# A change to a kernel

A Trainium2 kernel in raw Bass for eight cores. Each change is traced through the code before it is run; then its result is given, and at the end why.

## The inputs

From the reference program:

~~~python
D_MODEL = 1024
BATCH = 8
SEQ = 2048
DEPTH = 1
DEC_BATCH = 128
DEC_SEQ = 8
MIX_WIDTH = D_MODEL
GLA_WIDTH = MIX_WIDTH // 2
CONV_CH = MIX_WIDTH - GLA_WIDTH
GLA_HEADS = 4
GLA_DV = GLA_WIDTH // GLA_HEADS
GLA_DK = GLA_DV // 2
GLA_KW = GLA_HEADS * GLA_DK
GATE_RANK = 16
GATE_NORM = 16.0
GLA_CHUNK = 16
CONV_K = 3
D_FF = 4 * D_MODEL
N_MOD = 6
EPS = 1e-6
IN_SIZES = (GLA_KW, GLA_KW, GLA_WIDTH, GATE_RANK, GLA_WIDTH, CONV_CH, CONV_CH, CONV_CH)
D_IN_PROJ = 2 * GLA_KW + 2 * GLA_WIDTH + GATE_RANK + 3 * CONV_CH
def setup_inputs(seed: int = 0) -> dict:
    key = jax.random.key(seed)
    ks = jax.random.split(key, 24)
    nrm = lambda k, s, sc: jax.random.normal(k, s, jnp.float32) * sc
    return {
        "x_prompt": nrm(ks[0], (BATCH, SEQ, D_MODEL), 1.0),
        "x_sample": nrm(ks[1], (DEC_BATCH, DEC_SEQ, D_MODEL), 1.0),
        "state_gla": nrm(ks[2], (DEPTH, DEC_BATCH, GLA_HEADS, GLA_DK, GLA_DV), 0.3),
        "state_conv": nrm(ks[3], (DEPTH, DEC_BATCH, CONV_K - 1, CONV_CH), 1.0),
        "c_prompt": nrm(ks[4], (BATCH, D_MODEL), 1.0),
        "c_sample": nrm(ks[5], (DEC_BATCH, D_MODEL), 1.0),
        "w_ada": nrm(ks[6], (DEPTH, D_MODEL, N_MOD * D_MODEL), 0.5 * D_MODEL ** -0.5),
        "b_ada": nrm(ks[7], (DEPTH, N_MOD * D_MODEL), 0.02),
        "norm1_g": 1.0 + nrm(ks[8], (DEPTH, D_MODEL), 0.02),
        "w_in": nrm(ks[9], (DEPTH, D_MODEL, D_IN_PROJ), D_MODEL ** -0.5),
        "w_gate_up": nrm(ks[10], (DEPTH, GATE_RANK, GLA_KW), GATE_RANK ** -0.5),
        "b_gate": nrm(ks[11], (DEPTH, GLA_KW), 0.02),
        "gla_norm_g": 1.0 + nrm(ks[12], (DEPTH, GLA_WIDTH), 0.02),
        "w_conv": nrm(ks[13], (DEPTH, CONV_K, CONV_CH), CONV_K ** -0.5),
        "w_out": nrm(ks[14], (DEPTH, MIX_WIDTH, D_MODEL), MIX_WIDTH ** -0.5),
        "norm2_g": 1.0 + nrm(ks[15], (DEPTH, D_MODEL), 0.02),
        "w_up": nrm(ks[16], (DEPTH, D_MODEL, D_FF), D_MODEL ** -0.5),
        "w_down": nrm(ks[17], (DEPTH, D_FF, D_MODEL), D_FF ** -0.5),
        "final_g": 1.0 + nrm(ks[18], (D_MODEL,), 0.02),
    }
~~~

## The kernel

This version passes the check below. Parts that the changes do not touch are left out, as marked.

~~~python
from contextlib import ExitStack
import numpy as np
import ml_dtypes
import concourse.bass as bass
import concourse.mybir as mybir
from concourse.bass_utils import run_bass_kernel_spmd
F32 = mybir.dt.float32
BF16 = mybir.dt.bfloat16
AF = mybir.ActivationFunctionType
ALU = mybir.AluOpType
EPS = 1e-6
NCORES = 8
D = 1024
DIN = 3088
DFF = 4096
NE = 8
ESZ = DFF // NE
NT = 17
LAST = NT - 1
NX = 5
NB = 4
SPOS = 9
LAG = 3
NBLK = 9
NU = NBLK * NE
DT = NT + 4
VECS = (1, 0, 2, 4, 3, 5)
VEC_SLOT = {0: 0, 1: 1, 3: 2, 4: 3}
ADA_SLOT = (0, 1, 2, 0, 1, 2, 1, 2, 0, 1, 2, 0)
ADA_USE = [ADA_SLOT[:j + 1].count(ADA_SLOT[j]) for j in range(12)]
MOD_AT = {6: 6, 7: 7, 8: 9, 9: 8, 10: 10, 12: 11}
def V(apobj, dims):
    return bass.AP(apobj.tensor, apobj.offset, [list(apobj.ap[0])] + [list(d) for d in dims])
C_BG, C_WC, C_NG, C_GG, C_BA, C_EP, C_ES, C_SMT = 0, 2, 14, 30, 34, 82, 210, 338
NCF = 354
CB_ID, CB_MP, CB_MS, CB_SP, CB_SS = 0, 128, 256, 384, 640
NCB = 896
# ... lines 38 to 54 left out
def row_of(i):
    return i if i < SPOS else i - 1
def block_tiles(b):
    return [j for j in (2 * b, 2 * b + 1) if j < NT]
SEL_IN = {5: (10, 0), 6: (10, 1), 7: (11, 0), 8: (11, 1)}
def evac_after(u):
    d = u - LAG
    return d // NE if d >= 0 and d % NE == NE - 1 else None
def norms_in(u):
    b, e = u // NE, u % NE
    first, second = (2, 6) if b else (6, 7)
    if e in (first, second) and b + 1 < NBLK:
        j = 2 * (b + 1) + (e == second)
        if j < NT:
            return [NT + j]
    return []
def x_slot(n):
    return n if n < 7 else (n - 7) % NX
def x_use(n):
    return len([m for m in range(n + 1) if x_slot(m) == x_slot(n)])
def late_outs(k):
    return {5: (0, 1, None), 6: (2, 3, 4)}.get(k, (k - 2 if k > 6 else None, None, None))
def pe_order():
    yield "bT", 0
    yield "bT", 1
    yield "mod", 0
    yield "bT", 2
    yield "bT", 3
    for j in (1, 2, 3):
        yield "mod", j
    yield "bgz", 0
    yield "v", 0
    yield "bgu", 0
    yield "bgu", 1
    for j in (1, 2, 3):
        yield "v", j
    for m in range(4):
        yield "bqk", m
    yield "r", 0
    yield "r", 1
    yield "att", 0
    yield "r", 2
# ... lines 97 to 187 left out
            for n in norms_in(u):
                if n < DT:
                    yield "T", n
        if u in SEL_IN:
            yield "sel", SEL_IN[u]
        yield "down", u - LAG
def block_size(u):
    return 128 * len(block_tiles(u // NE))
def fills_of(u):
    return 4 * block_size(u) // 512
BANK = {"gz": 0, "gu": 0, "mod": 0, "v": 1, "oT": 1, "C": 2, "r": 3,
        "att": 4, "o": 4, "qk": 5, "kT": 5, "kv": 5, "B": 6, "T": 7, "H": 7}
UPS = (0, 1, 6, 7)
FIRST = (2, 3, 6, 7, 0)
def bank_uses():
    used, fills = {}, [0] * 8
    ring = [0]
    ring_first = [0]
    def use(key, bank):
        fills[bank] += 1
        used[key] = (bank, fills[bank])
    def next_up():
        ring[0] += 1
        return UPS[(ring[0] - 1) % 4]
    for what, i in pe_order():
        if what in ("bgz", "bgu", "bqk", "bH", "bC", "bB") or (what in ("v", "r") and i < NB) or (what == "mod" and i in (4, 5)):
            use((what, i), FIRST[ring_first[0] % 5])
            ring_first[0] += 1
        elif what == "mod" and i < 4:
            use(("mod", i), (0, 2, 3, 0)[i])
        elif what == "bT":
            if i == NB - 1:
                for q in range(4):
                    use(("bT", q), 4 + q)
        elif what == "T":
            bank = 7 if i != NT else 2
# ... lines 224 to 247 left out
def build_program():
    nc = bass.Bass("TRN2", target_bir_lowering=False)
    def din(name, shape, dt=F32):
        return nc.dram_tensor(name, list(shape), dt, kind="ExternalInput").ap()
    def dout(name, shape):
        return nc.dram_tensor(name, list(shape), F32, kind="ExternalOutput").ap()
# ... lines 254 to 258 left out
    w_ada = din("w_ada", [12, 128, 4096])
    b_row = din("b_ada_row", [1, 6 * D])
    w_vgd = din("w_in_vg", [128, 8 * 528])
# ... lines 262 to 275 left out
    x1d = nc.dram_tensor("x1_spill", [NT * 128, D], F32, kind="Internal").ap()
    U = bank_uses()
    with ExitStack() as es:
        E = es.enter_context
        def sb(name, shape, dt=F32):
            return E(nc.sbuf_tensor(name, list(shape), dt))
        def sem(name):
            return E(nc.semaphore(name))
        wmix = sb("wmix", [128, 4224 + 5 * 4096 + 8192], BF16)
        wpre = sb("wpre", [128, 6 * 4096], BF16)
        late = sb("late", [128, 4096])
        w_vg = wmix[:, 0:4224].rearrange("p (k n) -> p k n", k=8)
# ... lines 288 to 302 left out
        cst_f = sb("cst_f", [128, NCF])
# ... lines 304 to 307 left out
        modT = sb("modT", [128, 4, 8, 17])
        G = [sb("G_p", [128, D]), sb("G_s", [128, D])]
        modc = [sb(f"modc{i}", [18, 512]) for i in range(2)]
# ... lines 311 to 345 left out
        hTb = h2b.rearrange("p (k t) -> p k t", k=8)
# ... lines 347 to 360 left out
        def flat(t):
            return t[:, :, :].rearrange("p a b -> p (a b)")
        aT = [flat(hT[0]), flat(hT[1]), flat(za).bitcast(BF16), flat(zb).bitcast(BF16), flat(hin).bitcast(BF16)]
        pb = [E(nc.psum_tensor(f"pb{i}", [128, 512], F32)) for i in range(8)]
        pbb = [p[:, :].bitcast(BF16) for p in pb]
        ident_b = cst_b[:, CB_ID:CB_ID + 128]
        in_cst, in_cst2, in_cT, in_brow, in_us = sem("in_cst"), sem("in_cst2"), sem("in_cT"), sem("in_b_row"), sem("in_u_s")
        in_ada = [sem(f"in_ada{i}") for i in range(3)]
        in_vg, in_H, in_C, in_r, in_B, in_qk = [sem(f"in_w_{n}") for n in ("vg", "H", "C", "r", "B", "qk")]
        in_wo = sem("in_w_out")
        in_up = [sem(f"in_up{e}") for e in range(NE)]
        in_dn = [sem(f"in_dn{e}") for e in range(NE)]
        in_x = [sem(f"in_x{i}") for i in range(NX + 2)]
        in_xfirst = [sem(f"in_xfirst{i}") for i in range(NB + 1)]
        out_x = [sem(f"out_x{i}") for i in range(NX + 2)]
        in_sg, in_fg = sem("in_sg"), sem("in_fg")
        out_gs, out_cs, out_cp, out_gp = sem("out_glas"), sem("out_convs"), sem("out_convp"), sem("out_glap")
        full = [sem(f"bank_full{i}") for i in range(8)]
        free = [sem(f"bank_free{i}") for i in range(8)]
        cleared, nbg_neg, c_exp, c_sig, c_silu = [sem(n) for n in ("cleared", "nbg_neg", "c_exp", "c_sig", "c_silu")]
        modpost, qm_clear = sem("modpost"), sem("qm_clear")
# ... lines 382 to 388 left out
        qm_ready, qm_read, km_ready, sg_cast, sg_ready = [sem(n) for n in ("qm_ready", "qm_read", "km_ready", "sg_cast", "sg_ready")]
# ... lines 390 to 396 left out
        CONSTS_IN = 16 * 3
        def mod_bc(slot):
            return V(modT[:, slot, 0, 1:2], [[17, 8], [1, 16], [0, 8]])
        def by_seq(v):
            return v.rearrange("p (k s t) -> p k s t", k=8, s=16)
        def part(i):
            return slice(128 * i, 128 * (i + 1))
        def h_dst(n, kc):
            if n < NB:
                return hTb[:, kc, part(n)]
            if n < NT:
                return hT[n % 2][:, kc, :]
            j = n - NT
            return h2T[(j // 2) % 2][:, kc, (j % 2) * 128:(j % 2 + 1) * 128]
        def v_of(i):
            return v_b4[:, 512 * i:512 * (i + 1)] if i < NB else v_bf[i % 2]
        def sr_of(i):
            return f5[:, 512 * i:512 * (i + 1)] if i < NB else sr[i % 2]
        def er_of(i):
            return flat(hin) if i < NB and i % 2 else er[:, :]
        def mix_of(i, kc):
            return mixTb[:, kc, part(i)] if i < NB else mixT[i % 2][:, kc, :]
        def qin_of(i, hh):
            return qinb[hh][:, :, part(i)] if i < NB else qinz[hh]
        def kin_of(i):
            return kinb[:, :, part(i)] if i < NB else kin
        def eq_last(i, c):
            t = 512 * c + 128 * i + 127
            return eqb[:, t:t + 1] if i < NB else eq[i % 2][:, c, 127:128]
        def gates(i):
            return 1 if i < NB else i - NB + 2
        def qins(i):
            return 2 * (i - NB + 1)
        def conv_no(i):
            return i - NB + 1
        U_SHIFTS = LAST - NB + 1
        def h2_tile(j):
            return h2T[(j // 2) % 2][:, :, (j % 2) * 128:(j % 2 + 1) * 128]
        def transposed(n):
            return in_T[n % 2], 16 * len([m for m in range(DT, n + 1) if m % 2 == n % 2])
        def h2_count(j):
            return len([m for m in range(DT - NT, j + 1) if m != SPOS])
        RELU = {}
        FILLS = [(u, f) for u in range(NU) for f in range(fills_of(u))]
        for u, f in FILLS:
            RELU[u, f] = len(RELU) + 1
        def tensor_program(pe):
            def filled(key):
                pe.wait_ge(full[U[key][0]], U[key][1])
            def emptied(key):
                pe.wait_ge(free[U[key][0]], U[key][1])
            def take(key):
                b, n = U[key]
                if n > 1:
                    pe.wait_ge(free[b], n - 1)
                return b
            def group(b, out, lhsT, rhs, nk, signal=True):
                for kc in range(nk):
                    m = pe.matmul(out, lhsT=lhsT(kc), rhs=rhs(kc), start=(kc == 0), stop=(kc == nk - 1))
                if signal:
                    m.then_inc(full[b], 1)
            def by_feature(key, w, h):
                b = take(key)
                for j in range(4):
                    group(b, pb[b][:, j * 128:(j + 1) * 128], lambda kc: w[:, kc, j * 128:(j + 1) * 128],
                          lambda kc: h[:, kc, :], 8, j == 3)
            for what, i in pe_order():
                if what == "mod":
                    b = take(("mod", i))
                    pe.wait_ge(c_silu, 1)
                    a = ada[ADA_SLOT[i]]
                    pe.wait_ge(in_ada[ADA_SLOT[i]], 16 * ADA_USE[i])
                    if i // 2 in VEC_SLOT:
                        for h in range(4):
                            group(b, pb[b][:, h * 32:h * 32 + 17], lambda kc: a[:, kc, h * 128:(h + 1) * 128],
                                  lambda kc: scT[:, kc, :], 8, h == 3)
                    else:
                        group(b, pb[b][0:17, 0:512], lambda kc: scT[:, kc, :], lambda kc: a[:, kc, :], 8)
                elif what == "sel":
# ... lines 476 to 479 left out
                    esel = cst_f[0:18, C_EP:C_EP + 128] if g == 0 else cst_f[0:18, C_ES:C_ES + 128]
                    pe.matmul(pb[b][:, :], lhsT=esel, rhs=modc[j % 2][:, :], start=True, stop=True).then_inc(full[b], 1)
                elif what == "bT":
                    pe.wait_ge(in_cst, CONSTS_IN)
                    pe.wait_ge(xn_ready, i + 1)
                    for kc in range(8):
                        c0 = (kc % 2) * 512 + i * 128
                        t = pe.transpose(out=pbb[4 + kc // 2][:, c0:c0 + 128], in_=xn[i % 2][:, kc * 128:(kc + 1) * 128], identity=ident_b)
                        if i == NB - 1 and kc % 2:
                            t.then_inc(full[4 + kc // 2], 1)
                    if i < NB - 1:
                        t.then_inc(xn_read, 1)
                elif what == "T":
# ... lines 493 to 495 left out
                    for kc in range(8):
                        t = pe.transpose(out=pbb[b][:, kc * 128:(kc + 1) * 128], in_=xn[i % 2][:, kc * 128:(kc + 1) * 128],
                                         identity=ident_b)
                    t.then_inc(full[b], 1)
                elif what == "gz":
                    b = take(("gz", i))
                    pe.wait_ge(in_vg, 16)
                    if i == SPOS:
                        pe.wait_ge(mod_s, 1)
                    else:
                        emptied(("T", i))
                    group(b, pb[b][0:16, 0:128], lambda kc: w_vg[:, kc, 512:528], lambda kc: hT[i % 2][:, kc, :], 8)
                elif what == "bgz":
                    b = take((what, i))
                    pe.wait_ge(in_vg, 16)
                    for q in range(4):
                        emptied(("bT", q))
                    group(b, pb[b][0:16, :], lambda kc: w_vg[:, kc, 512:528], lambda kc: hTb[:, kc, :], 8)
                elif what == "bgu":
                    b = take((what, i))
                    emptied(("bgz", 0))
                    pe.wait_ge(in_cst, CONSTS_IN)
                    pe.matmul(pb[b][:, :], lhsT=wg_sb[0:16, i * 128:(i + 1) * 128], rhs=gzb, start=True, stop=True).then_inc(full[b], 1)
                elif what in ("bqk", "bH", "bC", "bB"):
                    w, arrived = {"bqk": (w_qk, in_qk), "bH": (w_H, in_H), "bC": (w_C, in_C), "bB": (w_B, in_B)}[what]
# ... lines 521 to 523 left out
                elif what == "H":
                    pe.wait_ge(in_H, 16)
                    by_feature(("H", i), w_H, hT[i % 2])
                elif what == "C":
                    pe.wait_ge(in_C, 16)
                    by_feature(("C", i), w_C, hT[i % 2])
                elif what == "B":
                    pe.wait_ge(in_B, 16)
                    by_feature(("B", i), w_B, hT[i % 2])
                elif what == "qk":
                    pe.wait_ge(in_qk, 16)
                    by_feature(("qk", i), w_qk, hT[i % 2])
                elif what == "gu":
                    b = take(("gu", i))
                    for c in range(2):
                        m = pe.matmul(pb[b][:, 128 + c * 128:256 + c * 128], lhsT=wg_sb[0:16, c * 128:(c + 1) * 128],
                                      rhs=gz_sb, start=True, stop=True)
                    m.then_inc(full[b], 1)
                elif what == "v":
                    b = take(("v", i))
                    group(b, pb[b][:, :], lambda kc: h_dst(i, kc), lambda kc: w_vg[:, kc, 0:512], 8)
                elif what == "r":
                    b = take(("r", i))
                    pe.wait_ge(in_r, 16)
                    group(b, pb[b][:, :], lambda kc: h_dst(i, kc), lambda kc: w_r[:, kc, :], 8)
                elif what == "att":
                    b = take(("kT", i))
                    emptied(("qk", i) if i >= NB else ("bqk", 3))
                    for c in range(2):
                        t = pe.transpose(out=pbb[b][:, c * 128:(c + 1) * 128], in_=kin_of(i)[:, c, :], identity=ident_b)
                    t.then_inc(full[b], 1)
                    b = take(("att", i))
                    if i < NB:
# ... lines 557 to 560 left out
                    for h in range(4):
                        m = pe.matmul(pb[b][:, h * 128:(h + 1) * 128], lhsT=kin_of(i)[:, h // 2, :], rhs=qin_of(i, h % 2)[:, h // 2, :],
                                      start=True, stop=True)
                    m.then_inc(full[b], 1)
                elif what == "o":
                    emptied(("v", i))
                    emptied(("att", i))
                    b = take(("o", i))
                    if i == SPOS:
                        pe.wait_ge(sg_cast, 4)
                    elif row_of(i) > 0:
                        pe.wait_ge(S_cast, row_of(i))
                    for h in range(4):
# ... lines 574 to 577 left out
                        else:
# ... lines 579 to 581 left out
                            if h < 3:
                                m.then_inc(qm_read, 1)
                    m.then_inc(full[b], 1)
                elif what == "kv":
                    emptied(("kT", i))
                    b = take(("kv", i))
                    for h in range(4):
                        c, hh = h // 2, h % 2
                        m = pe.matmul(pb[b][hh * 64:(hh + 1) * 64, c * 128:(c + 1) * 128], lhsT=kin_tok[:, h * 64:(h + 1) * 64],
                                      rhs=v_of(i)[:, h * 128:(h + 1) * 128], start=True, stop=True)
                    m.then_inc(full[b], 1)
                elif what == "kvs":
                    b = take((what, i))
# ... lines 595 to 615 left out
                elif what == "up":
                    b8, e = i // NE, i % NE
                    T = block_size(i)
# ... lines 619 to 635 left out
                elif what == "down":
                    b8, e = i // NE, i % NE
                    T = block_size(i)
# ... lines 639 to 647 left out
                    for u, t, half in parts:
# ... lines 649 to 655 left out
                        if e == NE - 1:
                            m.then_inc(full[b], 1)
        def act_order():
            yield "silu", 0
# ... lines 660 to 686 left out
            yield "oT", 1
            for k in range(NB, NT):
                if k > NB:
                    yield "oT", k - 2
                yield "gz", k
                yield "H", k
                if k == LAST:
                    yield "sq", NT + 1
                if k > NB:
                    yield "kT", k - 1
                yield "gu", k
                yield "v", k
                yield "eqek", k
# ... lines 700 to 712 left out
                    yield "sel", (5, 0)
                    yield "sel", (5, 1)
                yield "r", k
                if k == SPOS + 1:
                    for m in range(4, 8):
                        yield "km", m
                if k == SPOS - 1:
                    yield "sg_cast", 0
                if k + 2 <= NT:
                    yield "sq", k + 2
            yield "oT", LAST - 1
            yield "relu", 0
            yield "kT", LAST
            yield "relu", 1
# ... lines 727 to 741 left out
        def scalar_program(act):
            def filled(key):
                act.wait_ge(full[U[key][0]], U[key][1])
            def emptied(key):
                act.wait_ge(free[U[key][0]], U[key][1])
            fins = 0
            for what, i in act_order():
# ... lines 749 to 763 left out
                elif what == "sg_cast":
                    act.wait_ge(in_sg, 16)
                    for g in range(4):
                        act.activation(out=Ssbf[:, 4 * g:4 * g + 4, :, :], in_=sg[:, 4 * g:4 * g + 4, :, :], func=AF.Copy).then_inc(sg_cast, 1)
                elif what == "sq":
                    c = 3 * (i % 2)
# ... lines 770 to 784 left out
                    act.wait_ge(sq_done, i + 1)
                    act.activation(out=ss[:, c + 1:c + 2], in_=ss[:, c:c + 1], func=AF.Ln, scale=1.0 / D, bias=eps_ap).then_inc(ln_done, 1)
                    act.wait_ge(ln_done, i + 1)
                    act.activation(out=ss[:, c + 2:c + 3], in_=ss[:, c + 1:c + 2], func=AF.Exp, scale=-0.5).then_inc(rstd_ready, 1)
                elif what == "bT":
                    b = U["bT", i][0]
                    act.wait_ge(modpost, 2)
                    emptied(("mod", 2))
                    emptied(("mod", 3))
                    filled(("bT", i))
                    for kc in (2 * i, 2 * i + 1):
                        a = act.activation(out=hTb[:, kc, :], in_=pbb[b][:, (kc % 2) * 512:(kc % 2 + 1) * 512], func=AF.Identity,
                                           scale=modT[:, 0, kc, 0:1], bias=modT[:, 1, kc, 0:1])
                    a.then_inc(free[b], 1)
                elif what == "bgz":
# ... lines 800 to 817 left out
                elif what == "km":
# ... lines 819 to 824 left out
                    for q in (2 * i, 2 * i + 1):
                        act.activation(out=km[:, q % 8, :], in_=kin_tok, func=AF.Copy,
                                       scale=cst_f[:, C_SMT + q:C_SMT + q + 1]).then_inc(km_ready, 1)
                elif what == "bH":
                    filled((what, i))
# ... lines 830 to 935 left out
                elif what == "fin":
# ... lines 937 to 941 left out
                    else:
                        act.wait_ge(*transposed(last))
                    act.wait_ge(y_added, 2 * (i + 1))
                    if i >= 2:
# ... lines 946 to 951 left out
        def dve_order():
            yield "silu", 0
            yield "xn", 0
            yield "xn", 1
            yield "xn", 2
            yield "xn", 3
            for j in range(2):
                yield "modc", j
            yield "modpost", 0
            for j in (2, 3):
                yield "modc", j
            yield "bT", 0
            yield "bT", 2
            yield "xn", 4
            yield "bscan", 0
            for m in range(4):
                yield "bqk", m
            yield "r", 0
            yield "r", 1
# ... lines 971 to 986 left out
            for k in range(NB, NT):
# ... lines 988 to 1040 left out
                if end is not None:
                    yield "out", end
                if k == SPOS + 1:
                    yield "kve", 6
                    yield "kve", 7
                if k == 7:
                    yield "modpost", 1
            yield "qk", LAST
            yield "sqr", 0
            yield "out", LAST - 1
            yield "att", LAST
            yield "sqr", 1
            yield "S", LAST
# ... lines 1054 to 1072 left out
        def vector_program(dve):
            def filled(key):
                dve.wait_ge(full[U[key][0]], U[key][1])
            def emptied(key):
                dve.wait_ge(free[U[key][0]], U[key][1])
            tmp_read = [None, None]
            def take_tmp(half):
                if tmp_read[half]:
                    dve.wait_ge(*tmp_read[half])
            for what, i in dve_order():
                if what == "silu":
# ... lines 1084 to 1086 left out
                                      in1=ct_e.rearrange("p (k s) -> p k s", k=8), op=ALU.mult).then_inc(c_silu, 1)
                    dve.wait_ge(in_cst, CONSTS_IN)
                    dve.tensor_scalar(out=nbg[:, :], in0=cst_f[:, C_BG:C_BG + 2], scalar1=-1.0, scalar2=None, op0=ALU.mult).then_inc(nbg_neg, 1)
                elif what == "modc":
                    filled(("mod", i))
                    b = U["mod", i][0]
                    if i // 2 in VEC_SLOT:
                        dve.tensor_tensor(out=modT[:, VEC_SLOT[i // 2], 4 * (i % 2):4 * (i % 2) + 4, :],
                                          in0=pb[b][:, 0:128].rearrange("p (k s) -> p k s", k=4)[:, :, 0:17],
                                          in1=V(cst_f[:, C_BA + 4 * i:C_BA + 4 * i + 1], [[1, 4], [0, 17]]), op=ALU.add).then_inc(free[b], 1)
                    else:
                        if i >= 10:
                            filled(("sel", (i - 6, 1)))
                        dve.tensor_copy(out=modc[i % 2][0:17, :], in_=pb[b][0:17, 0:512]).then_inc(free[b], 1)
                elif what == "modpost":
                    slot, last = (0, 1) if i == 0 else (2, 7)
                    emptied(("mod", last - 1))
                    emptied(("mod", last))
                    dve.tensor_scalar(out=modT[:, slot, :, :], in0=modT[:, slot, :, :], scalar1=1.0, scalar2=None,
                                      op0=ALU.add).then_inc(modpost, 1)
                    dve.wait_ge(modpost, 2 * i + 1)
                    dve.tensor_tensor(out=modT[:, slot, :, :], in0=modT[:, slot, :, :], in1=V(cst_f[:, C_NG + 8 * i:C_NG + 8 * i + 1], [[1, 8], [0, 17]]),
                                      op=ALU.mult).then_inc(modpost, 1)
                elif what == "xn":
                    dve.wait_ge(rstd_ready, i + 1)
                    c = 3 * (i % 2) + 2
                    dve.tensor_scalar(out=xn[i % 2][:, :], in0=xr[x_slot(i)], scalar1=ss[:, c:c + 1], scalar2=None,
                                      op0=ALU.mult).then_inc(xn_ready, 1)
                elif what == "T" and i >= DT:
                    dve.wait_ge(modpost, 4)
                    for j in (8, 9):
                        emptied(("mod", j))
                    dve.wait_ge(*transposed(i))
                    if i == NT + SPOS:
                        for half in range(2):
                            take_tmp(half)
# ... lines 1123 to 1126 left out
                        for kc in range(8):
                            d = dve.tensor_scalar(out=h_dst(i, kc), in0=h_dst(i, kc), scalar1=modT[:, 2, kc, 0:1],
                                                  scalar2=modT[:, 3, kc, 0:1], op0=ALU.mult, op1=ALU.add)
                        d.then_inc(h2_ready, 1)
                elif what == "T":
                    b = U["T", i][0]
                    dve.wait_ge(modpost, 2 if i < NT else 4)
                    for j in (2, 3):
                        emptied(("mod", j if i < NT else 6 + j))
                    if i > NT + 3:
                        filled(("up", NE * ((i - NT) // 2 - 2) + NE - 1, 1))
                    filled(("T", i))
                    sc, sh = (0, 1) if i < NT else (2, 3)
# ... lines 1140 to 1145 left out
                        for kc in range(8):
                            d = dve.tensor_scalar(out=h_dst(i, kc), in0=pbb[b][:, kc * 128:(kc + 1) * 128], scalar1=modT[:, sc, kc, 0:1],
                                                  scalar2=modT[:, sh, kc, 0:1], op0=ALU.mult, op1=ALU.add)
                        d.then_inc(free[b], 1)
                elif what == "bT":
                    b = U["bT", i][0]
                    dve.wait_ge(modpost, 2)
                    emptied(("mod", 2))
                    emptied(("mod", 3))
                    filled(("bT", i))
                    for kc in (2 * i, 2 * i + 1):
                        d = dve.tensor_scalar(out=hTb[:, kc, :], in0=pbb[b][:, (kc % 2) * 512:(kc % 2 + 1) * 512], scalar1=modT[:, 0, kc, 0:1],
                                              scalar2=modT[:, 1, kc, 0:1], op0=ALU.mult, op1=ALU.add)
                    d.then_inc(free[b], 1)
                elif what == "bscan":
# ... lines 1161 to 1186 left out
                elif what == "bz":
                    dve.wait_ge(tap_c, i + 1)
                    dve.scalar_tensor_tensor(out=z_b4[:, i, 1:512], in0=u_b4[:, i, 0:511], scalar=wc[:, 1, i:i + 1], in1=z_b4[:, i, 1:512],
                                             op0=ALU.mult, op1=ALU.add).then_inc(tap_b, 1)
                    dve.wait_ge(tap_b, i + 1)
                    dve.scalar_tensor_tensor(out=z_b4[:, i, 2:512], in0=u_b4[:, i, 0:510], scalar=wc[:, 0, i:i + 1], in1=z_b4[:, i, 2:512],
                                             op0=ALU.mult, op1=ALU.add).then_inc(z_first, 1)
                elif what == "bB":
                    filled((what, i))
# ... lines 1196 to 1239 left out
                elif what == "scan":
# ... lines 1241 to 1244 left out
                    dve.tensor_tensor_scan(out=cum.rearrange("p c t -> p (c t)"), data0=cst_b[:, c0:c0 + 256],
                                           data1=el.rearrange("p c t -> p (c t)"), initial=0.0,
                                           op0=ALU.mult, op1=ALU.add).then_inc(cum_ready, 1)
                elif what == "qm":
                    dve.wait_ge(qin_ready, qins(SPOS))
# ... lines 1250 to 1256 left out
                elif what == "kve":
                    b = U["kvs", i][0]
                    filled(("kvs", i))
                    dve.tensor_tensor(out=sg[:, 2 * i:2 * i + 2, :, :], in0=pb[b][:, :].rearrange("p (s c v) -> p s c v", s=2, c=2),
                                      in1=sg[:, 2 * i:2 * i + 2, :, :], op=ALU.add).then_inc(free[b], 1)
                elif what == "S":
                    filled(("kv", i))
# ... lines 1264 to 1287 left out
                elif what == "sqr":
                    T = block_size(i)
# ... lines 1290 to 1295 left out
                elif what == "evac":
# ... lines 1297 to 1305 left out
                    if i == NBLK - 1:
                        emptied(("down", i, 0, 1))
                        x = xr[x_slot(NT + LAST)]
                        dve.tensor_tensor(out=x[:, 512:1024], in0=x[:, 512:1024], in1=tmpG[:, 512:1024], op=ALU.add).then_inc(y_last, 1)
                elif what == "fin" and i == LAST:
                    x = xr[x_slot(NT + i)]
# ... lines 1312 to 1322 left out
                                             op0=ALU.mult, op1=ALU.mult).then_inc(fin_done, 1)
        def pool_order():
            yield "ada", 0
            yield "x", 2
            yield "x", 3
            yield "ada", 1
            yield "ada", 2
            yield "clear", 0
            yield "w_in", 0
            yield "srr", 0
            yield "S", 0
            yield "Tm", 1
            yield "tap", 0
# ... lines 1336 to 1387 left out
        def gpsimd_program(pool):
            def filled(key):
                pool.wait_ge(full[U[key][0]], U[key][1])
            def emptied(key):
                pool.wait_ge(free[U[key][0]], U[key][1])
            def load_ada(j):
                if j == 8:
                    filled(("out", NB - 1, 1))
                elif j >= 3:
                    filled(("mod", max(m for m in range(j) if ADA_SLOT[m] == ADA_SLOT[j])))
                pool.dma_start(out=pre_chunk[ADA_SLOT[j]], in_=w_ada[j]).then_inc(in_ada[ADA_SLOT[j]], 16)
            for what, i in pool_order():
                if what == "clear":
# ... lines 1401 to 1414 left out
                elif what == "hist":
                    pool.tensor_copy(out=u_p[:, :, 0:2], in_=u_b4[:, :, 510:512]).then_inc(u_shift, 1)
                elif what == "ada":
                    load_ada(i)
                elif what == "x":
                    pool.dma_start(out=xr[i], in_=xp[i * 128:(i + 1) * 128, :]).then_inc(in_xfirst[i], 16)
                elif what == "w_in":
                    load_ada(3)
                    pool.dma_start(out=wmix[:, 0:4224], in_=w_vgd).then_inc(in_vg, 16)
                    pool.dma_start(out=xr[NB], in_=xp[NB * 128:(NB + 1) * 128, :]).then_inc(in_xfirst[NB], 16)
                    pool.dma_start(out=mix_chunk[4], in_=w_qkd).then_inc(in_qk, 16)
                    pool.dma_start(out=mix_chunk[2], in_=w_rd).then_inc(in_r, 16)
                    pool.dma_start(out=mix_chunk[0], in_=w_Hd).then_inc(in_H, 16)
                    pool.dma_start(out=mix_chunk[1], in_=w_Cd).then_inc(in_C, 16)
                    pool.dma_start(out=mix_chunk[3], in_=w_Bd).then_inc(in_B, 16)
                    load_ada(4)
                    load_ada(5)
                    for half in range(2):
                        pool.dma_start(out=mix_chunk[5 + half], in_=w_out[:, half * 4 * D:(half + 1) * 4 * D]).then_inc(in_wo, 16)
                elif what == "T":
# ... lines 1435 to 1440 left out
                    else:
                        t = SPOS % 2
                        dst = h2T[(SPOS // 2) % 2][:, :, t * 128:(t + 1) * 128].rearrange("p k (s t) -> p k s t", s=16)
                    pool.tensor_tensor(out=dst, in0=by_seq(tmpG[:, :]), in1=mod_bc(1 if i < NT else 3), op=ALU.add).then_inc(mod_s, 1)
                elif what == "u_state":
                    pool.wait_ge(in_us, 16)
                    pool.tensor_copy(out=u_s[:, :, :, 0:2], in_=u_s0.rearrange("p (c s j) -> p c s j", c=4, s=16)).then_inc(u_state, 1)
                elif what == "conv1" and i == SPOS:
# ... lines 1449 to 1457 left out
                    pool.wait_ge(z_b, conv_no(i))
                    pool.tensor_tensor(out=za[:, :, :], in0=za[:, :, :], in1=zb[:, :, :], op=ALU.add).then_inc(z_ab, 1)
                    pool.tensor_copy(out=u_s0.rearrange("p (c s j) -> p c s j", c=4, s=16), in_=u_s[:, :, :, 8:10]).then_inc(u_state, 1)
                elif what == "conv1":
# ... lines 1462 to 1469 left out
                    pool.wait_ge(z_b, conv_no(i))
                    pool.tensor_tensor(out=za[:, :, :], in0=za[:, :, :], in1=zb[:, :, :], op=ALU.add).then_inc(z_ab, 1)
                elif what == "conv2":
                    pool.wait_ge(z_ab, conv_no(i))
# ... lines 1474 to 1480 left out
                    pool.wait_ge(z_c, conv_no(i))
                    pool.tensor_tensor(out=za[:, :, :], in0=za[:, :, :], in1=zb[:, :, :], op=ALU.add).then_inc(z_ready, 1)
                    if i == LAST:
                        pool.tensor_copy(out=cv_p, in_=u_p[:, :, 128:130]).then_inc(u_shift, 1)
                    elif i != SPOS:
                        pool.tensor_copy(out=u_p[:, :, 0:2], in_=u_p[:, :, 128:130]).then_inc(u_shift, 1)
                elif what == "out":
                    x = xr[x_slot(i)]
                    for half in range(2):
                        emptied(("out", i, half))
                        pool.tensor_tensor(out=x[:, half * 512:(half + 1) * 512], in0=x[:, half * 512:(half + 1) * 512],
                                           in1=tmpG[:, half * 512:(half + 1) * 512], op=ALU.add).then_inc(x1_added, 1)
                elif what == "S":
                    emptied(("kv", i))
# ... lines 1495 to 1546 left out
        def sync_program(sp):
            def filled(key):
                sp.wait_ge(full[U[key][0]], U[key][1])
            def emptied(key):
                sp.wait_ge(free[U[key][0]], U[key][1])
# ... lines 1552 to 1564 left out
            def store_x1(j):
                sp.wait_ge(x1_added, 2 * (j + 1))
                sp.dma_start(out=x1d[j * 128:(j + 1) * 128, :], in_=xr[x_slot(j)]).then_inc(out_x[x_slot(j)], 16)
            def transpose(n):
                sp.wait_ge(xn_ready, n + 1)
                filled(("up", NE * ((n - NT) // 2 - 2) + NE - 1, 1))
                sp.dma_start_transpose(out=h2_tile(n - NT), in_=xn[n % 2][:, :]).then_inc(in_T[n % 2], 16)
            def load_brow(j):
                sp.dma_start(out=modc[j % 2][17:18, :], in_=b_row[:, j * 512:(j + 1) * 512]).then_inc(in_brow, 16)
# ... lines 1574 to 1580 left out
            sp.dma_start(out=cst_b[:, CB_MP:NCB], in_=cbd[:, CB_MP:NCB]).then_inc(in_cst2, 16)
            sp.dma_start(out=cst_f[:, C_EP:NCF], in_=cfd[:, C_EP:NCF]).then_inc(in_cst2, 16)
            load_brow(4)
            load_brow(5)
# ... lines 1585 to 1632 left out
            for s in range(NX + 2):
                last = s == x_slot(NT + LAST)
                sp.wait_ge(out_x[s], 16 * (len([n for n in range(2 * NT) if x_slot(n) == s]) + last))
            sp.wait_ge(out_cs, 16)
            sp.wait_ge(out_cp, 16)
# ... lines 1638 to 1645 left out
_CACHE = {}
def kernel(x_prompt, x_sample, state_gla, state_conv, c_prompt, c_sample, w_ada, b_ada, norm1_g, w_in,
# ... lines 1648 to 1656 left out
    chunk = lambda w: np.ascontiguousarray(w.reshape(-1, 128, w.shape[1]).transpose(1, 0, 2).reshape(128, -1))
    cols = lambda v: np.ascontiguousarray(v.reshape(-1, 128).T)
    wi, wa, wu, wd = f(w_in)[0], f(w_ada)[0], f(w_up)[0], f(w_down)[0]
    vecs = [cols(f(b_gate)[0])] + [cols(f(w_conv)[0][j]) for j in range(3)]
    vecs += [cols(f(norm1_g)[0]), cols(f(norm2_g)[0]), cols(f(gla_norm_g)[0])]
    ba = np.concatenate([f(b_ada)[0, v * D:(v + 1) * D] for v in VECS])
    vecs += [cols(ba)]
    shared = {
        "w_ada": np.stack([chunk(wa[:, v * D + h * 512:v * D + (h + 1) * 512]) for v in VECS for h in range(2)]),
        "b_ada_row": ba.reshape(1, -1),
        "w_in_vg": chunk(wi[:, 512:1040]), "w_in_H": chunk(wi[:, 2576:3088]), "w_in_C": chunk(wi[:, 2064:2576]),
        "w_in_r": chunk(wi[:, 1040:1552]), "w_in_B": chunk(wi[:, 1552:2064]), "w_in_qk": chunk(wi[:, 0:512]),
        "w_gate_up": f(w_gate_up)[0], "w_out": chunk(f(w_out)[0]),
        "w_up": np.stack([chunk(wu[:, e * ESZ:(e + 1) * ESZ]) for e in range(NE)]),
        "w_down": np.stack([chunk(wd[e * ESZ:(e + 1) * ESZ]) for e in range(NE)]),
# ... lines 1672 to 1699 left out
~~~

## The check

Each version is built for the chip and then run in the instruction-level simulator with its race detector on. The run must end, and the outputs must be finite and agree with the reference within bounds. A version can fail by a data race, a semaphore race, a deadlock, NaN or inf, wrong values, a read of memory that it has not written, or a refusal by the build. The simulator fills memory that was never written with NaN and refuses most reads of bytes that still belong to an earlier tile.

## Change 1, to the kernel above

~~~diff
--- before.py
+++ after.py
@@ -80,14 +80,15 @@
     yield "mod", 0
     yield "bT", 2
     yield "bT", 3
-    for j in (1, 2, 3):
-        yield "mod", j
-    yield "bgz", 0
-    yield "v", 0
+    yield "mod", 1
+    yield "vpart", 0
+    yield "mod", 2
+    yield "vpart", 1
+    yield "mod", 3
+    yield "vpart", 2
+    yield "vpart", 3
     yield "bgu", 0
     yield "bgu", 1
-    for j in (1, 2, 3):
-        yield "v", j
     for m in range(4):
         yield "bqk", m
     yield "r", 0
@@ -191,6 +192,9 @@
         if u in SEL_IN:
             yield "sel", SEL_IN[u]
         yield "down", u - LAG
+def vparts(q):
+    return {0: [(-1, (0,)), (0, (0,)), (1, (0,)), (2, (0,))],
+            1: [(-1, (1,)), (0, (1,)), (1, (1,)), (2, (1,)), (3, (0, 1))]}.get(q, [(j, (q,)) for j in range(-1, NB)])
 def block_size(u):
     return 128 * len(block_tiles(u // NE))
 def fills_of(u):
@@ -210,11 +214,17 @@
         ring[0] += 1
         return UPS[(ring[0] - 1) % 4]
     for what, i in pe_order():
-        if what in ("bgz", "bgu", "bqk", "bH", "bC", "bB") or (what in ("v", "r") and i < NB) or (what == "mod" and i in (4, 5)):
+        if what == "vpart":
+            for j, quarters in vparts(i):
+                if 0 in quarters:
+                    use(("bgz", 0) if j < 0 else ("v", j), (2, 3, 1, 4, 5)[j + 1])
+        elif what == "bgu":
+            use((what, i), 6 + i)
+        elif what in ("bqk", "bH", "bC", "bB") or (what == "r" and i < NB) or (what == "mod" and i in (4, 5)):
             use((what, i), FIRST[ring_first[0] % 5])
             ring_first[0] += 1
         elif what == "mod" and i < 4:
-            use(("mod", i), (0, 2, 3, 0)[i])
+            use(("mod", i), 0)
         elif what == "bT":
             if i == NB - 1:
                 for q in range(4):
@@ -366,7 +376,8 @@
         ident_b = cst_b[:, CB_ID:CB_ID + 128]
         in_cst, in_cst2, in_cT, in_brow, in_us = sem("in_cst"), sem("in_cst2"), sem("in_cT"), sem("in_b_row"), sem("in_u_s")
         in_ada = [sem(f"in_ada{i}") for i in range(3)]
-        in_vg, in_H, in_C, in_r, in_B, in_qk = [sem(f"in_w_{n}") for n in ("vg", "H", "C", "r", "B", "qk")]
+        in_vg = [sem(f"in_w_vg{i}") for i in range(2)]
+        in_H, in_C, in_r, in_B, in_qk = [sem(f"in_w_{n}") for n in ("H", "C", "r", "B", "qk")]
         in_wo = sem("in_w_out")
         in_up = [sem(f"in_up{e}") for e in range(NE)]
         in_dn = [sem(f"in_dn{e}") for e in range(NE)]
@@ -466,7 +477,7 @@
                     pe.wait_ge(c_silu, 1)
                     a = ada[ADA_SLOT[i]]
                     pe.wait_ge(in_ada[ADA_SLOT[i]], 16 * ADA_USE[i])
-                    if i // 2 in VEC_SLOT:
+                    if i < 4 or i // 2 in VEC_SLOT:
                         for h in range(4):
                             group(b, pb[b][:, h * 32:h * 32 + 17], lambda kc: a[:, kc, h * 128:(h + 1) * 128],
                                   lambda kc: scT[:, kc, :], 8, h == 3)
@@ -499,18 +510,26 @@
                     t.then_inc(full[b], 1)
                 elif what == "gz":
                     b = take(("gz", i))
-                    pe.wait_ge(in_vg, 16)
+                    pe.wait_ge(in_vg[1], 16)
                     if i == SPOS:
                         pe.wait_ge(mod_s, 1)
                     else:
                         emptied(("T", i))
                     group(b, pb[b][0:16, 0:128], lambda kc: w_vg[:, kc, 512:528], lambda kc: hT[i % 2][:, kc, :], 8)
-                elif what == "bgz":
-                    b = take((what, i))
-                    pe.wait_ge(in_vg, 16)
-                    for q in range(4):
-                        emptied(("bT", q))
-                    group(b, pb[b][0:16, :], lambda kc: w_vg[:, kc, 512:528], lambda kc: hTb[:, kc, :], 8)
+                elif what == "vpart":
+                    pe.wait_ge(in_vg[i // 2], 16)
+                    emptied(("bT", i))
+                    for j, quarters in vparts(i):
+                        key = ("bgz", 0) if j < 0 else ("v", j)
+                        b = take(key) if 0 in quarters else U[key][0]
+                        for q in quarters:
+                            for kc in (2 * q, 2 * q + 1):
+                                if j < 0:
+                                    m = pe.matmul(pb[b][0:16, :], lhsT=w_vg[:, kc, 512:528], rhs=hTb[:, kc, :], start=(kc == 0), stop=(kc == 7))
+                                else:
+                                    m = pe.matmul(pb[b][:, :], lhsT=h_dst(j, kc), rhs=w_vg[:, kc, 0:512], start=(kc == 0), stop=(kc == 7))
+                        if i == 3:
+                            m.then_inc(full[b], 1)
                 elif what == "bgu":
                     b = take((what, i))
                     emptied(("bgz", 0))
@@ -690,6 +709,8 @@
                     yield "oT", k - 2
                 yield "gz", k
                 yield "H", k
+                if k == SPOS:
+                    yield "sg_cast", 0
                 if k == LAST:
                     yield "sq", NT + 1
                 if k > NB:
@@ -716,8 +737,6 @@
                 if k == SPOS + 1:
                     for m in range(4, 8):
                         yield "km", m
-                if k == SPOS - 1:
-                    yield "sg_cast", 0
                 if k + 2 <= NT:
                     yield "sq", k + 2
             yield "oT", LAST - 1
@@ -788,9 +807,8 @@
                     act.activation(out=ss[:, c + 2:c + 3], in_=ss[:, c + 1:c + 2], func=AF.Exp, scale=-0.5).then_inc(rstd_ready, 1)
                 elif what == "bT":
                     b = U["bT", i][0]
-                    act.wait_ge(modpost, 2)
-                    emptied(("mod", 2))
-                    emptied(("mod", 3))
+                    act.wait_ge(modpost, 2 * i + 2)
+                    emptied(("mod", i))
                     filled(("bT", i))
                     for kc in (2 * i, 2 * i + 1):
                         a = act.activation(out=hTb[:, kc, :], in_=pbb[b][:, (kc % 2) * 512:(kc % 2 + 1) * 512], func=AF.Identity,
@@ -955,13 +973,11 @@
             yield "xn", 1
             yield "xn", 2
             yield "xn", 3
-            for j in range(2):
-                yield "modc", j
-            yield "modpost", 0
-            for j in (2, 3):
-                yield "modc", j
-            yield "bT", 0
-            yield "bT", 2
+            for q in range(4):
+                yield "modc", q
+                yield "modpost", q
+                if q % 2 == 0:
+                    yield "bT", q
             yield "xn", 4
             yield "bscan", 0
             for m in range(4):
@@ -1044,7 +1060,7 @@
                     yield "kve", 6
                     yield "kve", 7
                 if k == 7:
-                    yield "modpost", 1
+                    yield "modpost", 4
             yield "qk", LAST
             yield "sqr", 0
             yield "out", LAST - 1
@@ -1090,7 +1106,13 @@
                 elif what == "modc":
                     filled(("mod", i))
                     b = U["mod", i][0]
-                    if i // 2 in VEC_SLOT:
+                    if i < 4:
+                        for v in range(2):
+                            d = dve.tensor_tensor(out=modT[:, v, 2 * i:2 * i + 2, :],
+                                                  in0=pb[b][:, 64 * v:64 * v + 64].rearrange("p (k s) -> p k s", k=2)[:, :, 0:17],
+                                                  in1=V(cst_f[:, C_BA + 8 * v + 2 * i:C_BA + 8 * v + 2 * i + 1], [[1, 2], [0, 17]]), op=ALU.add)
+                        d.then_inc(free[b], 1)
+                    elif i // 2 in VEC_SLOT:
                         dve.tensor_tensor(out=modT[:, VEC_SLOT[i // 2], 4 * (i % 2):4 * (i % 2) + 4, :],
                                           in0=pb[b][:, 0:128].rearrange("p (k s) -> p k s", k=4)[:, :, 0:17],
                                           in1=V(cst_f[:, C_BA + 4 * i:C_BA + 4 * i + 1], [[1, 4], [0, 17]]), op=ALU.add).then_inc(free[b], 1)
@@ -1099,13 +1121,16 @@
                             filled(("sel", (i - 6, 1)))
                         dve.tensor_copy(out=modc[i % 2][0:17, :], in_=pb[b][0:17, 0:512]).then_inc(free[b], 1)
                 elif what == "modpost":
-                    slot, last = (0, 1) if i == 0 else (2, 7)
-                    emptied(("mod", last - 1))
+                    slot, kcs, last = (0, slice(2 * i, 2 * i + 2), i) if i < 4 else (2, slice(0, 8), 7)
+                    n = kcs.stop - kcs.start
+                    c0 = C_NG + slot * 4 + kcs.start
                     emptied(("mod", last))
-                    dve.tensor_scalar(out=modT[:, slot, :, :], in0=modT[:, slot, :, :], scalar1=1.0, scalar2=None,
+                    if i == 4:
+                        emptied(("mod", last - 1))
+                    dve.tensor_scalar(out=modT[:, slot, kcs, :], in0=modT[:, slot, kcs, :], scalar1=1.0, scalar2=None,
                                       op0=ALU.add).then_inc(modpost, 1)
                     dve.wait_ge(modpost, 2 * i + 1)
-                    dve.tensor_tensor(out=modT[:, slot, :, :], in0=modT[:, slot, :, :], in1=V(cst_f[:, C_NG + 8 * i:C_NG + 8 * i + 1], [[1, 8], [0, 17]]),
+                    dve.tensor_tensor(out=modT[:, slot, kcs, :], in0=modT[:, slot, kcs, :], in1=V(cst_f[:, c0:c0 + 1], [[1, n], [0, 17]]),
                                       op=ALU.mult).then_inc(modpost, 1)
                 elif what == "xn":
                     dve.wait_ge(rstd_ready, i + 1)
@@ -1113,7 +1138,7 @@
                     dve.tensor_scalar(out=xn[i % 2][:, :], in0=xr[x_slot(i)], scalar1=ss[:, c:c + 1], scalar2=None,
                                       op0=ALU.mult).then_inc(xn_ready, 1)
                 elif what == "T" and i >= DT:
-                    dve.wait_ge(modpost, 4)
+                    dve.wait_ge(modpost, 10)
                     for j in (8, 9):
                         emptied(("mod", j))
                     dve.wait_ge(*transposed(i))
@@ -1130,7 +1155,7 @@
                         d.then_inc(h2_ready, 1)
                 elif what == "T":
                     b = U["T", i][0]
-                    dve.wait_ge(modpost, 2 if i < NT else 4)
+                    dve.wait_ge(modpost, 8 if i < NT else 10)
                     for j in (2, 3):
                         emptied(("mod", j if i < NT else 6 + j))
                     if i > NT + 3:
@@ -1149,9 +1174,8 @@
                         d.then_inc(free[b], 1)
                 elif what == "bT":
                     b = U["bT", i][0]
-                    dve.wait_ge(modpost, 2)
-                    emptied(("mod", 2))
-                    emptied(("mod", 3))
+                    dve.wait_ge(modpost, 2 * i + 2)
+                    emptied(("mod", i))
                     filled(("bT", i))
                     for kc in (2 * i, 2 * i + 1):
                         d = dve.tensor_scalar(out=hTb[:, kc, :], in0=pbb[b][:, (kc % 2) * 512:(kc % 2 + 1) * 512], scalar1=modT[:, 0, kc, 0:1],
@@ -1326,6 +1350,7 @@
             yield "x", 2
             yield "x", 3
             yield "ada", 1
+            yield "vg", 0
             yield "ada", 2
             yield "clear", 0
             yield "w_in", 0
@@ -1418,9 +1443,11 @@
                     load_ada(i)
                 elif what == "x":
                     pool.dma_start(out=xr[i], in_=xp[i * 128:(i + 1) * 128, :]).then_inc(in_xfirst[i], 16)
+                elif what == "vg":
+                    pool.dma_start(out=wmix[:, 0:2112], in_=w_vgd[:, 0:2112]).then_inc(in_vg[0], 16)
                 elif what == "w_in":
+                    pool.dma_start(out=wmix[:, 2112:4224], in_=w_vgd[:, 2112:4224]).then_inc(in_vg[1], 16)
                     load_ada(3)
-                    pool.dma_start(out=wmix[:, 0:4224], in_=w_vgd).then_inc(in_vg, 16)
                     pool.dma_start(out=xr[NB], in_=xp[NB * 128:(NB + 1) * 128, :]).then_inc(in_xfirst[NB], 16)
                     pool.dma_start(out=mix_chunk[4], in_=w_qkd).then_inc(in_qk, 16)
                     pool.dma_start(out=mix_chunk[2], in_=w_rd).then_inc(in_r, 16)
@@ -1661,8 +1688,10 @@
     vecs += [cols(f(norm1_g)[0]), cols(f(norm2_g)[0]), cols(f(gla_norm_g)[0])]
     ba = np.concatenate([f(b_ada)[0, v * D:(v + 1) * D] for v in VECS])
     vecs += [cols(ba)]
+    parts = [np.concatenate([wa[:, v * D + 256 * q:v * D + 256 * (q + 1)] for v in VECS[:2]], axis=1) for q in range(4)]
+    parts += [wa[:, v * D + h * 512:v * D + (h + 1) * 512] for v in VECS[2:] for h in range(2)]
     shared = {
-        "w_ada": np.stack([chunk(wa[:, v * D + h * 512:v * D + (h + 1) * 512]) for v in VECS for h in range(2)]),
+        "w_ada": np.stack([chunk(w) for w in parts]),
         "b_ada_row": ba.reshape(1, -1),
         "w_in_vg": chunk(wi[:, 512:1040]), "w_in_H": chunk(wi[:, 2576:3088]), "w_in_C": chunk(wi[:, 2064:2576]),
         "w_in_r": chunk(wi[:, 1040:1552]), "w_in_B": chunk(wi[:, 1552:2064]), "w_in_qk": chunk(wi[:, 0:512]),
~~~

### Trace

1. The hunks in order.
   - `pe_order`: `bgz` and `v` 0..3 become `vpart` 0..3, interleaved with `mod` 1..3.
   - `vparts` lists the groups and quarters of each part.
   - `bank_uses`: bgz/v0/v1/v2/v3 go to banks 2/3/1/4/5, bgu to 6/7, mod 0..3 to bank 0. The FIRST ring now starts at `bqk`.
   - `in_vg` becomes two semaphores.
   - PE: `mod`, `gz` and the new `vpart`.
   - ACT: `sg_cast` moves from the end of trip 8 to after `H` 9. `bT` waits change.
   - DVE: `modc`, `modpost` and `bT` go by quarter; `T` waits become 8 and 10.
   - Pool: the w_vg load is split in halves.
   - Host: the first four `w_ada` chunks are repacked.

2. Host packing against `modc`. Is the column order the one that is read? Chunk q is 256 columns of vector VECS[0]=1, then 256 of VECS[1]=0, features 256q to 256q+255. PE group h writes columns h*32..h*32+16, so h=0,1 hold slot 0 and h=2,3 hold slot 1, feature chunks 2q and 2q+1. `modc` reads `64 * v:64 * v + 64` as two runs of 32, keeps 17, and writes `modT[:, v, 2 * i:2 * i + 2, :]`. The bias column is `C_BA + 8 * v + 2 * i`. `ba` is concatenated by VECS at 8 columns per vector, so this agrees. For q=3: chunks 6 and 7, columns C_BA+6 and C_BA+14. The list has 4+8=12 entries, and entries 4 to 11 keep their old order. The in0 shape [128,2,17] equals the output shape.

3. `modpost` counts. Trip q adds two: after q=0 the count is 2, after q=3 it is 8, after call 4 it is 10. The inner wait `2 * i + 1` is 1, 3, 5, 7, 9, each being the first increment of its own call. Norm columns: `C_NG + slot * 4 + kcs.start` is C_NG+2q for slot 0 and C_NG+8 for slot 2, with n=2 and 8. Before scaling, `emptied(("mod", last))` requires free[0]>=q+1, which is raised by the second of the two adds. The first add is earlier in the strict FIFO, as the Trainium skill (PSUM page) describes the VectorE queue. Call 4 also waits for mod 6 and 7.

4. Bank 0 for mod 0..3: fills 1..4. `take` makes mod 1 wait free[0]>=1, mod 3 wait >=3. Each `modc` increments it once, so no write meets DVE's read of the bank. Then r0, fifth in the new ring (bqk0..3 take 2, 3, 6, 7), takes bank 0 as fill 5 and waits free[0]>=4. The counts close.

5. Do `vpart` fills line up? Banks 4..7 already have fill 1 from `bT`. v2 is bank 4 fill 2, v3 is bank 5 fill 2, bgu0 bank 6 fill 2, bgu1 bank 7 fill 2; bgz, v0 and v1 are fill 1 of banks 2, 3 and 1.
   - Part 0: waits in_vg[0] and bT 0, starts bgz, v0, v1, v2 with kc 0,1. v2's `take` waits free[4]>=1, which is bT 0 evacuated.
   - Part 1: the same four with kc 2,3, then v3 with quarters (0,1), kc 0..3. Its `take` waits free[5]>=1.
   - Part 3: kc 6,7 for all five. `stop` falls on kc 7, and `if i == 3` is inside the j loop, so each of the five banks gets one increment.
   `start` is true only at kc 0. Could one open group clear another's bits? The Trainium skill (PSUM page) says first_mm clears one bank on the quadrants written; the five groups sit in five banks, and mod's restarts are in bank 0. No clash arises.

6. Operands per quarter. Part q reads `hTb` chunks 2q and 2q+1 after `emptied(("bT", i))`. Waits accumulate over parts 0..3, so later full-width reads by bqk and r follow all four. The evacuators need scale and shift of those chunks only: `modpost, 2 * i + 2` and `emptied(("mod", i))` supply slot 0 and slot 1. Weights: 2112 = 4*528, so half 0 holds kc 0..3, parts 0 and 1, and half 1 kc 4..7; `in_vg[i // 2]` selects 0,0,1,1. Tile `gz` waits only half 1, yet PE has already passed half 0.

7. Is there a cycle at start-up? PE order: bT0, bT1, mod0, bT2, bT3, mod1, part 0. DVE does the four xn first, then modc0, modpost0, and bT 0, which needs full[4], raised in PE's bT3. modc1 needs mod1, which precedes part 0 on PE. Part 0 needs bT 0, already earlier on DVE. mod2 needs modc1. Part 1 needs ACT's bT 1, which waits modpost 4. DVE's bT 2 needs modpost 6; part 3 needs ACT's bT 3 at modpost 8. DVE's next item, xn 4, comes after all of these. The exact places of ACT's bT items are left out, but their new waits depend only on this chain.

8. Pool. The order is ada 0, ada 1, vg half 0, ada 2, clear, vg half 1, load_ada(3). load_ada(3) waits full[0]>=1 (mod 0), 4 waits >=2, 5 waits >=3. PE's mod 1..3 need only chunks 1 and 2, then chunk 3. Chunk 3 is issued after mod 0 is filled; mod 3 needs `in_ada[0]`>=32. Both vg halves are issued before any of these pool waits. No cycle. Nothing printed writes wmix columns 0..4223 besides these loads.

9. Ring shift. Seven items left the ring. Does a new holder block? Originally r0 had to wait for v3 in bank 3 and bqk2 for v1, so all v's were drained before att 0. Now kT 0 takes bank 5 after v3 and att 0 takes bank 4 after v2, the same requirement. bqk0 and bqk1 wait for bgz and v0; bqk2 and bqk3 wait for the two bgu. Previously bqk0 and bqk1 waited for the bgu, and v3 for v0. From r1 on, the item five places back is the same as before. Later fixed-bank fills are counted from this same order. Part of that code is left out, so only the counting, not each later predecessor, can be checked.

10. `sg_cast`. It runs after ACT's `H` 9. Readers: `o` of SPOS waits `sg_cast, 4`. `kve` overwrites sg after kvs, which uses km; the last km items are in trip 10, and kin_tok of tile 9 comes from `kT` 9, also in trip 10, after the cast on ACT's FIFO. Its only wait is in_sg, so it adds no cycle.

11. Weighing. No fault followed. The riskiest new access is v2/v3 matmul writes into banks 4 and 5 while transposed inputs are being evacuated; `b = take(key) if 0 in quarters` with fill 2 closes it. Residual doubt lies in left-out evacuation orders under the shifted ring. The forecast is a pass.

Verdict before the run: it passes the check (chance of passing: 86 in 100).

### Result

The version passed the check.

## Why change 1 passed

A near version failed with a semaphore race:

~~~text
SemaphoreRace: PE (I-155) waits for semaphore $108 in_w_vg >= 16, which can be met by Pool (I-11034) (incremented it to 16) and also by Pool (I-11043) (incremented it to 32): on hardware the wait may pass after either.
~~~

From that version to this one:

~~~diff
--- before.py
+++ after.py
@@ -377,5 +377,6 @@
         in_cst, in_cst2, in_cT, in_brow, in_us = sem("in_cst"), sem("in_cst2"), sem("in_cT"), sem("in_b_row"), sem("in_u_s")
         in_ada = [sem(f"in_ada{i}") for i in range(3)]
-        in_vg, in_H, in_C, in_r, in_B, in_qk = [sem(f"in_w_{n}") for n in ("vg", "H", "C", "r", "B", "qk")]
+        in_vg = [sem(f"in_w_vg{i}") for i in range(2)]
+        in_H, in_C, in_r, in_B, in_qk = [sem(f"in_w_{n}") for n in ("H", "C", "r", "B", "qk")]
         in_wo = sem("in_w_out")
         in_up = [sem(f"in_up{e}") for e in range(NE)]
@@ -510,5 +511,5 @@
                 elif what == "gz":
                     b = take(("gz", i))
-                    pe.wait_ge(in_vg, 32)
+                    pe.wait_ge(in_vg[1], 16)
                     if i == SPOS:
                         pe.wait_ge(mod_s, 1)
@@ -517,5 +518,5 @@
                     group(b, pb[b][0:16, 0:128], lambda kc: w_vg[:, kc, 512:528], lambda kc: hT[i % 2][:, kc, :], 8)
                 elif what == "vpart":
-                    pe.wait_ge(in_vg, 16 * (1 + i // 2))
+                    pe.wait_ge(in_vg[i // 2], 16)
                     emptied(("bT", i))
                     for j, quarters in vparts(i):
@@ -1444,7 +1445,7 @@
                     pool.dma_start(out=xr[i], in_=xp[i * 128:(i + 1) * 128, :]).then_inc(in_xfirst[i], 16)
                 elif what == "vg":
-                    pool.dma_start(out=wmix[:, 0:2112], in_=w_vgd[:, 0:2112]).then_inc(in_vg, 16)
+                    pool.dma_start(out=wmix[:, 0:2112], in_=w_vgd[:, 0:2112]).then_inc(in_vg[0], 16)
                 elif what == "w_in":
-                    pool.dma_start(out=wmix[:, 2112:4224], in_=w_vgd[:, 2112:4224]).then_inc(in_vg, 16)
+                    pool.dma_start(out=wmix[:, 2112:4224], in_=w_vgd[:, 2112:4224]).then_inc(in_vg[1], 16)
                     load_ada(3)
                     pool.dma_start(out=xr[NB], in_=xp[NB * 128:(NB + 1) * 128, :]).then_inc(in_xfirst[NB], 16)
~~~

The easiest place to break is the split weight load. Pool starts `wmix[:, 0:2112]` in `vg` and `wmix[:, 2112:4224]` in `w_in`, and no printed line makes the second wait for the first. PE's parts 0 and 1 read kc 0..3, so they need the first half whole; parts 2 and 3 need the second.

In the near version both loads did `.then_inc(in_vg, 16)` and `vpart` waited `in_vg, 16 * (1 + i // 2)`, which is 16 for parts 0 and 1. The message says exactly that: PE's wait for `in_w_vg >= 16` can be met by Pool I-11034 (to 16) and by Pool I-11043 (to 32). PE I-155 is likely part 0's wait; the two Pool ids are likely the two halves, in program order.

The deciding rule is in the message, and the Trainium skill (DMA page) gives its mechanism: engines post their increments one by one, so with two DMAs in flight on one semaphore a count of 16 may include the later DMA's increments while the earlier has not fully landed.

Here `pe.wait_ge(in_vg[i // 2], 16)` gives each half its own semaphore, so 16 means that half. Stale weights on a chip: not run.

The trace in hindsight. The forecast was right. Step 6 decided the exposed place: it matched kc 0..3 to parts 0 and 1, and `in_vg[i // 2]` to 0,0,1,1. It checked which half each part needs, but never asked whether one count could be met by both loads, so the reason for two semaphores is missing. Step 11 named banks 4 and 5 as the riskiest access instead. Step 9's "the same requirement" names only the waits for v3 and v2: v1 now sits in bank 1, and no wait on bank 1 is printed before `att` 0, where bqk2 waited on bank 0 for it before. Step 7 (ACT's `bT` positions), step 8 (`clear`), step 9 (later fills) and step 10 (`kvs` using `km`) rested on left-out lines. The pass settles the doubt about evacuation orders under the shifted ring, for the simulator only.

To carry over. When one load is split into several DMAs that are in flight together, check that every wait for less than all of them counts on a semaphore that only the DMAs it needs increment, unless any other increment of it is ordered after the wait or after the increments that the wait counts.
